# A change to a kernel

A Trainium2 kernel in Tile for eight cores. Each change is traced through the code before it is run; then its result is given, and at the end why.

## The inputs

From the reference program:

~~~python
D_MODEL = 1024
BATCH = 1
SEQ = 1024
DEPTH = 1
SSD_EXPAND = 2
SSD_INNER = SSD_EXPAND * D_MODEL
SSD_HEAD_DIM = 64
SSD_HEADS = SSD_INNER // SSD_HEAD_DIM
SSD_GROUPS = 4
SSD_HEADS_PER_GROUP = SSD_HEADS // SSD_GROUPS
SSD_STATE = 128
SSD_CONV = 4
SSD_CHUNK = 128
SSD_CONV_DIM = SSD_INNER + 2 * SSD_GROUPS * SSD_STATE
POOL_WINDOWS = (2, 4, 8, 16)
POOL_GROUPS = len(POOL_WINDOWS)
POOL_WIDTH = D_MODEL
POOL_GROUP_DIM = POOL_WIDTH // POOL_GROUPS
FFN_HIDDEN = 2816
FFN_CONV = 3
N_BRANCHES = 2
N_MOD = 6
EPS = 1e-6
IN_WIDTH = SSD_INNER + SSD_CONV_DIM + SSD_HEADS + POOL_WIDTH + N_BRANCHES * D_MODEL
kernel_name = "hybrid_ssd_pool_convglu_adaln_block"
_first_inputs = setup_float32
_narrow_inputs = setup_float32
~~~

The reference program's inputs, by name, type and shape, before any split over the cores:

~~~text
x: bfloat16 [1, 1024, 1024]
c: bfloat16 [1, 1024]
w_ada: bfloat16 [1, 1024, 6144]
b_ada: bfloat16 [1, 6144]
g_norm1: bfloat16 [1, 1024]
w_in: bfloat16 [1, 1024, 8224]
ssd_conv_w: bfloat16 [1, 4, 3072]
ssd_conv_b: bfloat16 [1, 3072]
ssd_dt_bias: bfloat16 [1, 32]
ssd_a_log: bfloat16 [1, 32]
ssd_d: bfloat16 [1, 32]
g_ssd_norm: bfloat16 [1, 2048]
w_ssd_out: bfloat16 [1, 2048, 1024]
w_pool_grp: bfloat16 [1, 4, 256, 256]
pool_scale: bfloat16 [1, 1024]
w_pool_out: bfloat16 [1, 1024, 1024]
w_out: bfloat16 [1, 1024, 1024]
g_norm2: bfloat16 [1, 1024]
w_ffn_in: bfloat16 [1, 1024, 5632]
ffn_conv_w: bfloat16 [1, 3, 2816]
ffn_conv_b: bfloat16 [1, 2816]
w_ffn_out: bfloat16 [1, 2816, 1024]
g_final: bfloat16 [1024]
~~~

## The kernel

This version passes the check below. Parts that the changes do not touch are left out, as marked.

~~~python
from contextlib import ExitStack
import numpy as np
import ml_dtypes
import concourse.bass as bass
import concourse.tile as tile
from concourse.libnrt import ArmIdentity, get_dma_mask_from_physical
from concourse import mybir
BF = mybir.dt.bfloat16
F32 = mybir.dt.float32
ALU = mybir.AluOpType
ACTF = mybir.ActivationFunctionType
GROUPS = [list(range(8))]
EPS = 1e-6
NW = 31
def input_shard_spec():
    return {}
def _tables():
    i = np.arange(128)
    ident = np.eye(128, dtype=np.float32)
    tri = (i[:, None] <= i[None, :]).astype(np.float32)
    sel = np.zeros((128, 32), np.float32)
    for s in range(3):
# ... lines 23 to 25 left out
    for r in range(8):
        w = 2 ** (r // 2 + 1)
        d = i[None, :] - i[:, None]
        inw = ((d >= 0) & (d < w)).astype(np.float32)
        cnt = np.minimum(i + 1, w).astype(np.float32)
        band[r, :, 0] = inw / cnt[None, :] - ident
        band[r, :, 1] = inw / w - ident
        dp = d + 128
        band[r, :, 2] = ((dp >= 0) & (dp < w)).astype(np.float32) / w
    return consts, band.reshape(8 * 128, 384).astype(ml_dtypes.bfloat16)
def kernel(tc: tile.TileContext, ins: dict, outs: list) -> None:
    nc = tc.nc
    V, S, T, G, Q = nc.vector, nc.scalar, nc.tensor, nc.gpsimd, nc.sync
# ... lines 39 to 41 left out
    band_d = nc.inline_tensor(band_np, name="band_tab")
    pid = nc.partition_id()
    grp = pid // 2
    par = pid % 2
    def xchg(dst, src, pattern, repeat, behind=None):
        with tc.collective(replica_groups=GROUPS, shared_outs=[dst], sems=1) as cc:
            if behind is not None:
                order_ins(cc.barrier_signals[0], behind.ins)
            (rs,) = cc.sems
            kw = {"repeat": pattern} if repeat else {"rearrange": pattern}
            inc = cc.remote_dma_broadcast_einops(dst, src, remote_sem=rs, **kw)
            cc.wait_inc(rs, inc, acquire=[dst])
            return cc.last_trigger
    def after(dma, trig):
        tc.add_manual_dep(
            dma.ins,
            trig.ins.name,
            mybir.DependencyInfo(mybir.DependencyClass.Sync, mybir.DependencyReason.DATA),
            reason="behind the exchange on the DMA engines",
        )
    def arms(engines):
        for arm in tc.SwitchCoreId(engines):
            mates = [ArmIdentity(int(arm) // 8 * 8 + j, n=512) for j in range(8)]
            yield arm, arm.logical % 8, {m.logical % 8: m.pa for m in mates}
    def order(later, first):
        order_ins(later.ins, first.ins)
    def order_ins(later, first):
        tc.add_manual_dep(
            later,
            first.name,
            mybir.DependencyInfo(mybir.DependencyClass.NoSync, mybir.DependencyReason.DATA),
            reason="queue order",
        )
    with (
# ... lines 76 to 79 left out
        tc.psum_pool(name="pC", bufs=2) as pC,
        tc.psum_pool(name="pD", bufs=1) as pD,
    ):
        es1 = ExitStack()
        c1 = es1.enter_context(tc.sbuf_pool(name="c1", bufs=1))
        t1 = es1.enter_context(tc.sbuf_pool(name="t1", bufs=2))
        def wtile(shape, name, dt=BF):
            return wt.tile(shape, dt, name=name, tag="w")
        def psA(name="psa"):
            return pA.tile([128, 512], F32, name=name, tag="a")
        rot = [0]
        def psR(name):
            i = rot[0] % 7
            rot[0] += 1
            pool, tag = ((pA, "a"), (pB, "b"), (pA, "a"), (pC, "c"), (pA, "a"), (pB, "b"), (pC, "c"))[i]
            return pool.tile([128, 512], F32, name=name, tag=tag)
        wi = ins["w_in"][0].rearrange("(k p) n -> p k n", p=128)
        wada_v = ins["w_ada"][0].rearrange("(p k) n -> p k n", k=8)
        c_sb = cs.tile([128, 8], BF, name="c_sb")
        S.dma_start(out=c_sb[:], in_=ins["c"][0].rearrange("(p k) -> p k", k=8))
        xt = [wtile([128, 2, 1024], "xt%d" % q) for q in range(4)]
        def load_x(c):
            return Q.dma_start(out=xt[c // 2][:, c % 2, :], in_=ins["x"][0, 128 * c : 128 * c + 128, :])
        for c in range(2):
            load_x(c)
        wada0 = wtile([128, 8, 256], "wada0")
        Q.dma_start(out=wada0[:], in_=wada_v[:, :, bass.ds(pid * 256, 256)])
        bada0 = cs.tile([1, 256], BF, name="bada0")
        Q.dma_start(out=bada0[:], in_=ins["b_ada"][:, bass.ds(pid * 256, 256)])
        for c in range(2, 4):
            load_x(c)
        wxs = wtile([128, 8, 256], "wxs")
        Q.dma_start(out=wxs[:, :, 0:128], in_=wi[:, :, bass.ds(pid * 256 + 2048, 128)])
        consts = cs.tile([128, 288], BF, name="consts")
        G.dma_start(out=consts[:], in_=consts_d[:, :])
        rows0 = cs.tile([8, 128], BF, name="rows0")
        G.dma_start(out=rows0[:], in_=ins["g_norm1"][0].rearrange("(k c) -> k c", c=128))
        rows1 = cs.tile([32, 128], BF, name="rows1")
        V.memset(rows1[:], 0.0)
        cw = ins["ssd_conv_w"][0]
        cb = ins["ssd_conv_b"][0]
        G.dma_start(
            out=rows1[0:8, :],
            in_=cw[:, 0:2048].rearrange("k (r b c) -> k r b c", r=8, c=128)[:, bass.ds(pid, 1), :, :],
        )
        G.dma_start(
            out=rows1[8:12, :],
            in_=cw[:, 2048:3072].rearrange("k (g c) -> k g c", c=128)[:, bass.ds(par * 4 + grp, 1), :],
        )
        G.dma_start(out=rows1[16:18, :], in_=cb[0:2048].rearrange("(r b c) -> r b c", r=8, c=128)[bass.ds(pid, 1), :, :])
        G.dma_start(
            out=rows1[18:19, :], in_=cb[2048:3072].rearrange("(g c) -> g c", c=128)[bass.ds(par * 4 + grp, 1), :]
        )
        base_e = cs.tile([128, 4], F32, name="base_e")
        V.memset(base_e[:], 2.718281828459045)
        sc = cs.tile([128, 8], BF, name="sc")
        S.activation(sc[:], c_sb[:], ACTF.Silu)
        ident = consts[:, 0:128]
        tri = cs.tile([128, 128], F32, name="tri")
        i_tri = V.tensor_copy(tri[:], consts[:, 128:256])
        sel = consts[0:96, 256:288]
        c512 = cs.tile([128, 1], BF, name="c512")
        V.memset(c512[:], 1.0 / 512)
        ones_bf = cs.tile([128, 128], BF, name="ones_bf")
        V.memset(ones_bf[:], 1.0)
        tribig = cs.tile([128, 128], BF, name="tribig")
        V.tensor_scalar(out=tribig[:], in0=tri[:], scalar1=-1.0e30, scalar2=1.0e30, op0=ALU.mult, op1=ALU.add)
        warm_src = c1.tile([128, 512], BF, name="warm_src")
        V.memset(warm_src[:], 0.0)
        ones_f = cs.tile([128, 128], F32, name="ones_f")
        V.memset(ones_f[:], 1.0)
        mhalf = cs.tile([128, 4], F32, name="mhalf")
        V.memset(mhalf[:], -0.5)
        eps_t = cs.tile([128, 1], F32, name="eps_t")
        V.memset(eps_t[:], EPS)
        i_snd = []
        def warm(n, behind=None):
            ps = pD.tile([128, 512], F32, name="warm", tag="d")
            for _ in range(n):
                i = T.matmul(ps[:], warm_src[:, 0:128], warm_src[:], start=True, stop=True)
                if behind is not None:
                    order(i, behind)
            return i
        def mod_part(parts, tag):
            ps = psA("mod")
            for j, (w, col, bt, bc_) in enumerate(parts):
                for k in range(8):
                    T.matmul(ps[:, j : j + 1], w[:, k, col : col + 128], sc[:, k : k + 1], start=(k == 0), stop=False)
                T.matmul(ps[:, j : j + 1], bt[0:1, bc_ : bc_ + 128], ones_bf[0:1, 0:1], start=False, stop=True)
            n = len(parts)
            snd = cs.tile([128, n], F32, name="msnd" + tag)
            i_snd.append(V.tensor_copy(snd[:], ps[:, 0:n]))
            rcv = cs.tile([128, 8, n], F32, name="mrcv" + tag)
            return snd, rcv
        warm(10)
        msnd0, mrcv0 = mod_part([(wada0, 128 * j, bada0, 128 * j) for j in range(2)], "0")
        trig0 = xchg(mrcv0[:], msnd0[:], "R p f -> S p R f", True)
        mod0 = mrcv0[:].rearrange("p r f -> p (r f)")
        after(Q.dma_start(out=wxs[:, :, 128:256], in_=wi[:, :, bass.ds(pid * 256 + 2176, 128)]), i_snd[0])
        for c in range(4, 8):
            load_x(c)
        wBC = wtile([128, 8, 128], "wBC")
        Q.dma_start(out=wBC[:], in_=wi[:, :, bass.ds(par * 512 + grp * 128 + 4096, 128)])
        wdt = c1.tile([128, 8, 4], BF, name="wdt")
        Q.dma_start(out=wdt[:], in_=wi[:, :, bass.ds(pid * 4 + 5120, 4)])
        raw = [wtile([128, 2, 1024], "raw%d" % q) for q in range(2)]
        wz = wtile([128, 8, 256], "wz")
        Q.dma_start(out=wz[:], in_=wi[:, :, bass.ds(pid * 256, 256)])
        band = c1.tile([128, 3, 128], BF, name="band")
        Q.dma_start(out=band[:], in_=band_d[bass.ds(pid * 128, 128), :])
        wada1 = [wtile([128, 8, 256], "wada%d" % (q + 1)) for q in range(2)]
        for q in range(2):
            Q.dma_start(out=wada1[q][:], in_=wada_v[:, :, bass.ds(pid * 512 + (2048 + 256 * q), 256)])
        bada1 = cs.tile([1, 512], BF, name="bada1")
        Q.dma_start(out=bada1[:], in_=ins["b_ada"][:, bass.ds(pid * 512 + 2048, 512)])
        wpl = wtile([128, 8, 128], "wpl")
        Q.dma_start(out=wpl[:], in_=wi[:, :, bass.ds(pid * 128 + 5152, 128)])
        wgt = wtile([128, 8, 256], "wgt")
        Q.dma_start(out=wgt[:, :, 128:256], in_=wi[:, :, bass.ds(pid * 128 + 7200, 128)])
        Q.dma_start(out=wgt[:, :, 0:128], in_=wi[:, :, bass.ds(pid * 128 + 6176, 128)])
        uT = [wtile([128, 2, 1024], "uT%d" % q) for q in range(4)]
        x_own = cs.tile([128, 1024], BF, name="x_own")
        Q.dma_start(out=x_own[:], in_=ins["x"][0, bass.ds(pid * 128, 128), :])
        pr = psA("rowsT")
        T.matmul(pr[:, 0:8], rows0[:], consts[0:8, 0:8], start=True, stop=True)
        g1c = cs.tile([128, 8], F32, name="g1c")
        i_g1c = V.tensor_copy(g1c[:], pr[:, 0:8])
        i_msnd0 = i_snd[0]
        a1 = cs.tile([128, 8], F32, name="a1")
        V.scalar_tensor_tensor(out=a1[:], in0=mod0[:, 8:16], scalar=1.0, in1=g1c[:], op0=ALU.add, op1=ALU.mult)
        s1 = mod0[:, 0:8]
        T_last = [None]
        def uT_k(k):
            return uT[k // 2][:, k % 2, :]
        ssq = cs.tile([128, 9], F32, name="ssq")
        rs1 = cs.tile([128, 8], F32, name="rs1")
        diag = c1.tile([128, 8, 128], BF, name="diag", tag="diag")
        sz = c1.tile([128, 2, 1024], BF, name="sz")
        junk2 = sz[:].rearrange("p b l -> p (b l)")
        def norm_sq(c, eng):
            src = xt[c // 2][:, c % 2, :]
            if eng == "a":
                return S.activation(junk2[:, 0:1024], src, ACTF.Square, accum_out=ssq[:, c : c + 1])
            return V.scalar_tensor_tensor(
                out=junk2[:, 1024:2048], in0=src, scalar=1.0, in1=src, op0=ALU.mult, op1=ALU.mult,
                accum_out=ssq[:, c : c + 1],
            )
        def norm_sq_split(c):
            src = xt[c // 2][:, c % 2, :]
            S.activation(junk2[:, 0:512], src[:, 0:512], ACTF.Square, accum_out=ssq[:, c : c + 1])
            V.scalar_tensor_tensor(
                out=junk2[:, 1024:1536], in0=src[:, 512:1024], scalar=1.0, in1=src[:, 512:1024], op0=ALU.mult,
                op1=ALU.mult, accum_out=ssq[:, 8:9],
            )
            V.tensor_tensor(out=ssq[:, c : c + 1], in0=ssq[:, c : c + 1], in1=ssq[:, 8:9], op=ALU.add)
        def norm_rs(c0, c1_):
            hs = slice(c0, c1_)
            ve = t1.tile([128, 4], F32, name="ve")
            n = c1_ - c0
            V.tensor_scalar(out=ve[:, 0:n], in0=ssq[:, hs], scalar1=1.0 / 1024, scalar2=EPS, op0=ALU.mult, op1=ALU.add)
            ip = G.tensor_tensor(out=rs1[:, hs], in0=ve[:, 0:n], in1=mhalf[:, 0:n], op=ALU.pow)
            for c in range(c0, c1_):
                idg = V.tensor_scalar(out=diag[:, c, :], in0=ident, scalar1=rs1[:, c : c + 1], scalar2=None, op0=ALU.mult)
            return ip, idg
        def make_uT(half):
            ev = {}
            for k in range(8):
                ps = psR("xT")
                for i in range(4):
                    c = 4 * half + i
                    T.matmul(
                        ps[:, 128 * i : 128 * i + 128],
                        xt[c // 2][:, c % 2, 128 * k : 128 * k + 128],
                        diag[:, c, :],
                        start=True,
                        stop=True,
                    )
                dst = uT_k(k)[:, 512 * half : 512 * half + 512]
                if k % 2 == 0:
                    ev["a"] = S.activation(dst, ps[:], ACTF.Identity, bias=s1[:, k : k + 1], scale=a1[:, k : k + 1])
                else:
                    ev["v"] = V.tensor_scalar(
                        out=dst, in0=ps[:], scalar1=a1[:, k : k + 1], scalar2=s1[:, k : k + 1], op0=ALU.mult, op1=ALU.add
                    )
            return ev
        norm_sq(0, "a")
        norm_sq(1, "v")
        norm_sq(2, "a")
        norm_rs(0, 2)
        norm_sq_split(3)
        ipow, idg = norm_rs(2, 4)
        order(i_g1c, i_msnd0)
        order(i_tri, i_msnd0)
        lates = [G.dma_start(
            out=rows1[20:22, :],
            in_=ins["g_ssd_norm"][0].rearrange("(r b c) -> r b c", r=8, c=128)[bass.ds(pid, 1), :, :],
        )]
        sd4 = cs.tile([128, 4], BF, name="sd4")
        lates.append(G.dma_start(out=sd4[:], in_=ins["ssd_d"][:, bass.ds(pid * 4, 4)].partition_broadcast(128)))
        db4 = cs.tile([128, 4], BF, name="db4")
        lates.append(G.dma_start(out=db4[:], in_=ins["ssd_dt_bias"][:, bass.ds(pid * 4, 4)].partition_broadcast(128)))
        al4 = cs.tile([128, 4], BF, name="al4")
        lates.append(G.dma_start(out=al4[:], in_=ins["ssd_a_log"][:, bass.ds(pid * 4, 4)].partition_broadcast(128)))
        for d in lates:
            order(d, ipow)
        ev = {}
        for q in range(2):
            for kk in range(4):
                ps = psR("xT")
                for j in range(2):
                    k = 2 * kk + j
                    for i in range(2):
                        c = 2 * q + i
                        T_last[0] = T.matmul(
                            ps[:, 256 * j + 128 * i : 256 * j + 128 * i + 128],
                            xt[c // 2][:, c % 2, 128 * k : 128 * k + 128],
                            diag[:, c, :],
                            start=True,
                            stop=True,
                        )
                for j in range(2):
                    k = 2 * kk + j
                    dst = uT_k(k)[:, 256 * q : 256 * q + 256]
                    src = ps[:, 256 * j : 256 * j + 256]
                    if j == 0:
                        ev["a"] = S.activation(dst, src, ACTF.Identity, bias=s1[:, k : k + 1], scale=a1[:, k : k + 1])
                    else:
                        ev["v"] = V.tensor_scalar(
                            out=dst, in0=src, scalar1=a1[:, k : k + 1], scalar2=s1[:, k : k + 1], op0=ALU.mult, op1=ALU.add
                        )
            if q == 0:
                warm(3, T_last[0])
        for c in range(4, 8):
            order(norm_sq(c, "av"[c % 2]), ev["av"[c % 2]])
        ipow, _ = norm_rs(4, 8)
        pr1 = psA("rowsT1")
        T.matmul(pr1[:, 0:32], rows1[:], consts[0:32, 0:32], start=True, stop=True)
        colT = cs.tile([128, 32], F32, name="colT")
        V.tensor_copy(colT[:], pr1[:, 0:32])
        gcol = cs.tile([128, 2], BF, name="gcol")
        V.tensor_copy(gcol[:], colT[:, 20:22])
        def proj(ps, w, col, half, k0=0, k1=8):
            first = None
            for k in range(k0, k1):
                i = T.matmul(
                    ps[:],
                    w[:, k, col : col + 128],
                    uT_k(k)[:, 512 * half : 512 * half + 512],
                    start=(k == 0),
                    stop=(k == 7),
                )
                first = first or i
            T_last[0] = i
            return first
        post = [c1.tile([128, 1024], BF, name="post%d" % q) for q in range(2)]
        bcp = c1.tile([128, 2, 1024], BF, name="bcp")
        post += [bcp[:, 0, :], bcp[:, 1, :]]
        def tapcol(blk, k):
            i = k * 2 + blk if blk < 2 else 8 + k
            return colT[:, i : i + 1]
        silus = []
        prs = []
        i_ln = []
        def conv_pair(blks, half):
            o = 512 * half
            accs, raws = [], []
            for blk in blks:
                ps = psR("proj")
                w, col = ((wxs, 128 * blk) if blk < 2 else (wBC, 128 * (blk - 2)))
                prs.append((proj(ps, w, col, half), T_last[0]))
                rw = raw[blk // 2][:, blk % 2, :]
                S.copy(rw[:, o : 512 + o], ps[:])
                acc = t1.tile([128, 512], F32, name="acc", bufs=3)
                i = G.tensor_scalar(
                    out=acc[:], in0=rw[:, o : 512 + o], scalar1=tapcol(blk, 3), scalar2=colT[:, 16 + blk : 17 + blk], op0=ALU.mult, op1=ALU.add
                )
                order(i, ipow)
                accs.append(acc)
                raws.append(rw)
            return lambda: conv_rest(blks, half, o, accs, raws)
        def conv_rest(blks, half, o, accs, raws):
            for k in (2, 1, 0):
                d = 3 - k
                lo = d if half == 0 else 0
                for blk, rw, acc in zip(blks, raws, accs):
                    i = V.scalar_tensor_tensor(
                        out=acc[:, lo:512],
                        in0=rw[:, o + lo - d : o + 512 - d],
                        scalar=tapcol(blk, k),
                        in1=acc[:, lo:512],
                        op0=ALU.mult,
                        op1=ALU.add,
                    )
                    order(i, ev1["v"])
            for blk, acc in zip(blks, accs):
                dst = post[blk][:, o : o + 512] if blk < 2 else bcp[:, bass.ds(par, 1), o : o + 512]
                src = acc[:] if blk < 2 else acc[:].unsqueeze(1)
                silus.append(S.activation(dst, src, ACTF.Silu))
        dx = cs.tile([128, 8, 4], F32, name="dx")
        dt = cs.tile([128, 32], F32, name="dt")
        nda = cs.tile([128, 8, 4], F32, name="nda")
        nac = cs.tile([128, 64], F32, name="nac")
        etot = cs.tile([128, 32], F32, name="etot")
        dif = cs.tile([128, 32], F32, name="dif")
        dte = cs.tile([128, 32], F32, name="dte")
        spl = cs.tile([128, 3, 32], BF, name="spl")
        acT = cs.tile([96, 128], BF, name="acT")
        def dt_proj():
            ps = psA("dtp")
            for c in range(8):
                for k in range(8):
# ... lines 391 to 397 left out
            idx = V.tensor_tensor(
                out=dx[:],
                in0=ps[:, 0:32].rearrange("p (c h) -> p c h", h=4),
                in1=db4[:].unsqueeze(1).to_broadcast([128, 8, 4]),
                op=ALU.add,
            )
            i_ln.append(S.activation(dt[:].rearrange("p (c h) -> p c h", h=4), dx[:], ACTF.Softplus))
            order(i_ln[0], silus[-1])
            return idx
        a4 = cs.tile([128, 4], F32, name="a4")
        def dt_rest():
            V.tensor_tensor(
                out=nda[:],
                in0=dt[:].rearrange("p (c h) -> p c h", h=4),
                in1=a4[:].unsqueeze(1).to_broadcast([128, 8, 4]),
                op=ALU.mult,
            )
        def dt_acum():
            nda2 = nda[:].rearrange("p c h -> p (c h)")
            ps2 = psA("acp")
            i_acp = T.matmul(ps2[:, 0:32], tri[:], nda2, start=True, stop=True)
            order(i_acp, i_zp[1])
# ... lines 420 to 423 left out
            r1 = cs.tile([128, 32], F32, name="r1")
            V.tensor_tensor(out=r1[:], in0=nac[:, 0:32], in1=spl[:, 0, :], op=ALU.subtract)
            V.tensor_copy(spl[:, 1, :], r1[:])
            r2 = cs.tile([128, 32], F32, name="r2")
            V.tensor_tensor(out=r2[:], in0=r1[:], in1=spl[:, 1, :], op=ALU.subtract)
            V.tensor_copy(spl[:, 2, :], r2[:])
        def dt_split():
            ps3 = psA("act")
            i = T.matmul(ps3[0:96, 0:128], spl[:].rearrange("p a b -> p (a b)"), ident, start=True, stop=True)
            order(i, i_zp[3])
            V.tensor_copy(acT[:], ps3[0:96, 0:128])
        def z_block(b, half):
            ps = psR("proj")
            i = proj(ps, wz, 128 * b, half)
            order(i, prs[-1][1])
            i_zp.append(T_last[0])
            o = 512 * half
            silus.append(S.activation(sz[:, b, o : o + 512], ps[:], ACTF.Silu))
            if i_ln:
                order(silus[-1], i_ln[0])
        V_pid = pid
        c01 = conv_pair((0, 1), 0)
        c2_ = conv_pair((2,), 0)
# ... lines 447 to 453 left out
        with tc.collective(replica_groups=GROUPS, shared_outs=[bcp[:]], sems=1, alternate_barrier_sems=True) as cb2:
            for arm, rank, by_rank in arms([mybir.EngineType.Pool]):
                mask = get_dma_mask_from_physical(by_rank[rank].phys, by_rank[rank ^ 1].phys)
                cb2.remote_dma(
                    bcp[:, rank % 2, :],
                    bcp[:, rank % 2, :],
                    remote_sem=cb2.sems[0],
                    pid=by_rank[rank ^ 1].pnc,
                    routing_id=by_rank[rank ^ 1].rid,
                    dma_engine_mask=mask,
# ... lines 464 to 466 left out
        al4f = cs.tile([128, 4], F32, name="al4f")
        order(V.tensor_copy(al4f[:], al4[:]), idx)
        order(G.tensor_tensor(out=a4[:], in0=base_e[:], in1=al4f[:], op=ALU.pow), ipow)
        dd = c1.tile([128, 2, 128], BF, name="dd")
        dcol = cs.tile([128, 2], F32, name="dcol")
        for b in range(2):
            for h in range(2):
                i = V.tensor_copy(dcol[64 * h : 64 * h + 64, b : b + 1], sd4[64 * h : 64 * h + 64, 2 * b + h : 2 * b + h + 1])
                order(i, idx)
            V.tensor_scalar(out=dd[:, b, :], in0=ident, scalar1=dcol[:, b : b + 1], scalar2=None, op0=ALU.mult)
        dt_rest()
        conv_pair((0, 1), 1)()
        snd1 = c1.tile([128, 8, 2, 128], BF, name="snd1")
        rcv1 = cs.tile([128, 8, 2, 128], BF, name="rcv1")
        rcv2 = cs.tile([128, 8, 129], F32, name="rcv2")
        snd2 = c1.tile([128, 8, 129], F32, name="snd2")
        snd3 = c1.tile([128, 8, 128], BF, name="snd3")
        rcv3 = cs.tile([128, 8, 128], BF, name="rcv3")
        st = cs.tile([128, 4, 64], F32, name="st")
        stb = [cs.tile([128, 4, 64], BF, name="stb%d" % q) for q in range(2)]
        def ssd_pre(half):
            o = 512 * half
            p1b = psA("tpB")[:].bitcast(BF)
            BT = t1.tile([128, 4, 128], BF, name="BT")
            for i in range(4):
                T.transpose(p1b[:, 128 * i : 128 * i + 128], post[2][:, o + 128 * i : o + 128 * i + 128], ident)
            S.copy(BT[:].rearrange("p a b -> p (a b)"), p1b[:, 0:512])
            p3 = psA("cb")
            for i in range(4):
                sl = slice(o + 128 * i, o + 128 * i + 128)
                T.matmul(p3[:, 128 * i : 128 * i + 128], post[2][:, sl], post[3][:, sl], start=True, stop=True)
            cbm = t1.tile([128, 4, 128], BF, name="cbm")
            V.tensor_copy(cbm[:].rearrange("p c l -> p (c l)"), p3[:])
            p2b = psA("tpX")[:].bitcast(BF)
            for i in range(4):
                for b in range(2):
# ... lines 503 to 507 left out
            xdt = t1.tile([128, 4, 4, 64], BF, name="xdt")
# ... lines 509 to 514 left out
            xde = t1.tile([128, 4, 4, 64], BF, name="xde")
            return BT, xdt, xde, cbm
        def ssd_A1(c):
            tok = slice(128 * c, 128 * c + 128)
            bc = pB.tile([128, 4, 128], F32, name="bc", tag="b")
            for h in range(4):
# ... lines 521 to 527 left out
                )
            Cp = None
            if c > 0:
                E = t1.tile([128, 4, 128], BF, name="E")
                S.activation(E[:], bc[:], ACTF.Exp, scale=-1.0)
                Cp = t1.tile([128, 4, 128], BF, name="Cp")
                G.tensor_tensor(
                    out=Cp[:], in0=E[:], in1=post[3][:, tok].unsqueeze(1).to_broadcast([128, 4, 128]), op=ALU.mult
                )
            return bc, Cp
        def ssd_A2(c, pre, bc):
            BT, xdt, xde, cbm = pre
# ... lines 540 to 548 left out
            dec = t1.tile([128, 4, 128], BF, name="dec")
            for h in range(4):
                i_dec = S.activation(
                    dec[:, h, :], bc[:, h, :], ACTF.Exp, bias=nac[:, 4 * c + h : 4 * c + h + 1], scale=-1.0
                )
                order(i_dec, exps[1])
# ... lines 555 to 559 left out
            )
            return dec, i_mask
        def ssd_M(c, pre, dec):
            M = t1.tile([128, 4, 128], BF, name="M")
            V.tensor_tensor(
                out=M[:], in0=dec[:], in1=pre[3][:, c % 4, :].unsqueeze(1).to_broadcast([128, 4, 128]), op=ALU.mult
            )
            return M
        def ssd_B(c, pre, M, Cp):
            BT, xdt, xde, cbm = pre
            i = c % 4
            tok = slice(128 * c, 128 * c + 128)
            yb = pC.tile([128, 512], F32, name="yb", tag="c")
            last = None
            for b in range(2):
                T.matmul(
# ... lines 576 to 597 left out
            if c < 7:
                sp = pD.tile([128, 512], F32, name="sp", tag="d")
# ... lines 600 to 603 left out
                if c == 0:
                    V.tensor_copy(st[:], spv)
                else:
                    for h in range(4):
                        V.scalar_tensor_tensor(
# ... lines 609 to 612 left out
                            op0=ALU.mult,
                            op1=ALU.add,
                        )
                G.tensor_copy(stb[c % 2][:], st[:])
            yz = t1.tile([128, 2, 128], BF, name="yz")
# ... lines 618 to 620 left out
            sq = t1.tile([128, 2, 128], BF, name="sq")
# ... lines 622 to 624 left out
            )
            return yb, sq, i_s2, last
        i_ss = []
        def ssd_C(c, yb, sq, *_):
            for b in range(2):
                last = T.matmul(yb[:, 256:257], sq[:, b, :], c512[:], start=(b == 0), stop=(b == 1))
            i_ss.append(S.copy(snd2[:, c, 128:129], yb[:, 256:257]))
            return last
        ptok = c1.tile([128, 8, 128], BF, name="ptok", tag="diag")
        def gate_units(q, half, dst):
            hold = {}
            def first(behind):
                hold["ps"] = psA("gate")
                order(proj(hold["ps"], wgt, 128 * q, half, 0, 4), behind)
            def second(behind):
                order(proj(hold["ps"], wgt, 128 * q, half, 4, 8), behind)
                i = S.activation(
                    dst[:, 4 * half : 4 * half + 4], hold["ps"][:].rearrange("p (c l) -> p c l", l=128), ACTF.Tanh, scale=0.5
                )
                return i
            return [first, second]
        def ptok_units(half):
            hold = {}
            def part(i0):
                if i0 == 0:
                    hold["ps"] = psA("ptok")
                ps = hold["ps"]
                for i in range(i0, i0 + 2):
# ... lines 653 to 661 left out
                if i0 == 2:
                    S.copy(ptok[:, 4 * half : 4 * half + 4, :], ps[:].rearrange("p (c l) -> p c l", l=128))
            return [lambda: part(0), lambda: part(2)]
        def band_unit(half):
            ps = psA("pool")
            for i in range(4):
                c = 4 * half + i
                T.matmul(
                    ps[:, 128 * i : 128 * i + 128], ptok[:, c, :], band[:, 0 if c == 0 else 1, :], start=True, stop=(c == 0)
                )
                if c > 0:
                    T.matmul(ps[:, 128 * i : 128 * i + 128], ptok[:, c - 1, :], band[:, 2, :], start=False, stop=True)
            V.tensor_copy(snd1[:, 4 * half : 4 * half + 4, 1, :], ps[:].rearrange("p (c l) -> p c l", l=128))
# ... lines 675 to 687 left out
        def fill(c):
            if plan[c]:
                u, held = plan[c].pop(0)
                u(i_bc[c]) if held else u()
        z_block(1, 0)
        dt_acum()
# ... lines 694 to 697 left out
        exps = [
            S.activation(etot[:], nac[:, 32:64], ACTF.Exp, scale=-1.0),
            S.activation(dte[:], dif[:], ACTF.Exp),
        ]
        for e in exps:
# ... lines 703 to 711 left out
        for c in range(8):
# ... lines 713 to 716 left out
            if c == 6:
                m16 = cs.tile([128, 32], BF, name="m16")
                i_m16 = V.tensor_copy(m16[:], mod1)
                prm = psA("modT")
                i_mt = T.matmul(prm[0:32, 0:128], m16[:], ident, start=True, stop=True)
                mrow = cs.tile([32, 128], BF, name="mrow")
                V.tensor_scalar(out=mrow[:], in0=prm[0:32, 0:128], scalar1=0.5, scalar2=None, op0=ALU.mult)
                order(i_mt, i_bc[5])
                order(i_m16, st_B[4][2])
# ... lines 726 to 731 left out
            M = ssd_M(c, pre[c // 4], dec)
# ... lines 733 to 746 left out
        wpg = wtile([128, 4, 2, 256], "wpg")
        after(Q.dma_start(out=wpg[:], in_=ins["w_pool_grp"][0].rearrange("g (i p) n -> p g i n", p=128)), i_bcp)
        wpo = []
        for q in range(4):
# ... lines 751 to 763 left out
        rows2 = cs.tile([128, 128], BF, name="rows2")
        rows3 = cs.tile([128, 128], BF, name="rows3")
        V.memset(rows2[:], 0.0)
        V.memset(rows3[:], 0.0)
        for k in range(3):
            after(Q.dma_start(out=rows2[22 * k : 22 * k + 22, :], in_=ins["ffn_conv_w"][0, k].rearrange("(i c) -> i c", c=128)), trig1)
        after(Q.dma_start(out=rows2[66:88, :], in_=ins["ffn_conv_b"][0].rearrange("(i c) -> i c", c=128)), trig1)
        after(Q.dma_start(out=rows3[0:8, :], in_=ins["g_norm2"][0].rearrange("(k c) -> k c", c=128)), trig1)
        after(Q.dma_start(out=rows3[8:16, :], in_=ins["pool_scale"][0].rearrange("(k c) -> k c", c=128)), trig1)
        wfg, wfv, wfo = [], [], []
        wf = ins["w_ffn_in"][0].rearrange("(k p) n -> p k n", p=128)
        def load_wfg(q0, q1, trig=None):
            for q in range(q0, q1):
                t = wtile([128, 8, 256], "wfg%d" % q)
                d = Q.dma_start(out=t[:], in_=wf[:, :, 2816 + 256 * q : 3072 + 256 * q])
                if trig is not None:
                    after(d, trig)
                wfg.append(t)
        load_wfg(0, 5)
        gates_d = nc.dram_tensor("gate_rows", [32, 128], BF)
        i_gd = Q.dma_start(out=gates_d[:, :], in_=mrow[:])
        gate1b = cs.tile([128, 1024], BF, name="gate1b")
        gate2b = cs.tile([128, 1024], BF, name="gate2b")
        for t, r in ((gate1b, 0), (gate2b, 24)):
            d = Q.dma_start(
                out=t[:], in_=gates_d[r : r + 8, :].rearrange("(o r) c -> o (r c)", o=1).partition_broadcast(128)
            )
            after(d, i_gd if r == 0 else trig3)
        load_wfg(5, 11, trig3)
        es1.close()
# ... lines 794 to 796 left out
        gfin = c2.tile([128, 1024], BF, name="gfin")
        after(Q.dma_start(out=gfin[:], in_=ins["g_final"].rearrange("(o d) -> o d", o=1).partition_broadcast(128)), trig3)
        pr2 = psA("rowsT")
        T.matmul(pr2[:, 0:128], rows2[:], ident, start=True, stop=True)
        T.matmul(pr2[:, 128:256], rows3[:], ident, start=True, stop=True)
        fcol = cs.tile([128, 88], F32, name="fcol")
        V.tensor_copy(fcol[:], pr2[:, 0:88])
        g2col = cs.tile([128, 16], F32, name="g2col")
        V.tensor_copy(g2col[:], pr2[:, 128:144])
        psc = g2col[:, 8:16]
        a2 = cs.tile([128, 8], F32, name="a2")
        V.scalar_tensor_tensor(out=a2[:], in0=mod1[:, 16:24], scalar=1.0, in1=g2col[:, 0:8], op0=ALU.add, op1=ALU.mult)
        s2 = mod1[:, 8:16]
        pb = c2.tile([128, 8, 128], BF, name="pb")
        for half in range(2):
            ps = psA("pg")
            for jj in range(4):
                j = 4 * half + jj
# ... lines 815 to 830 left out
        vs = cs.tile([128, 4, 1], F32, name="vs")
        i_vs = V.scalar_tensor_tensor(
            out=vs[:], in0=rv[:, :, 0, 128:129], scalar=EPS, in1=rv[:, :, 1, 128:129], op0=ALU.add, op1=ALU.add
        )
        rsg4 = cs.tile([128, 4], F32, name="rsg4")
        i_pow = G.tensor_tensor(out=rsg4[:], in0=vs[:].rearrange("p g o -> p (g o)"), in1=mhalf[:], op=ALU.pow)
        cx.wait_inc(cx.sems[2], inc3, acquire=[rcv3[:]])
        esx.close()
        dg4 = c2.tile([128, 4, 128], BF, name="dg4")
        rsg = c2.tile([128, 4, 128], BF, name="rsg")
        psg = [pB.tile([128, 512], F32, name="rsgB", tag="b"), pC.tile([128, 512], F32, name="rsgC", tag="c")]
        order(i_vs, i_pb)
        for g in range(4):
            i_dg4 = V.tensor_scalar(out=dg4[:, g, :], in0=ident, scalar1=rsg4[:, g : g + 1], scalar2=None, op0=ALU.mult)
        i_rg = []
        def rsg_mm():
            for g in range(4):
                i_rg.append(T.matmul(psg[g // 2][:, 128 * (g % 2) : 128 * (g % 2) + 128], ones_bf[:], dg4[:, g, :], start=True, stop=True))
                order(i_rg[-1], i_yb2[0])
                if g % 2:
                    S.copy(
                        rsg[:, g - 1 : g + 1, :].rearrange("p g l -> p (g l)"), psg[g // 2][:, 0:256]
                    )
        i_yb2 = [None]
        mb_ = c2.tile([128, 22 * 128], BF, name="mb", tag="sA")
        mb = mb_[:, 0:2048].bitcast(F32).rearrange("p (a b) -> p a b", b=128)
        for half in range(2):
            ps = psA("yb2")
            for jj in range(4):
                j = 4 * half + jj
# ... lines 861 to 873 left out
            i_mb = V.scalar_tensor_tensor(
# ... lines 875 to 877 left out
                in1=ps[:].rearrange("p (c l) -> p c l", l=128),
                op0=ALU.add,
                op1=ALU.mult,
            )
        yn_ = c2.tile([128, 22 * 128], BF, name="yn", tag="sB")
# ... lines 883 to 895 left out
        mT = c2.tile([128, 8, 128], BF, name="mT")
        for half in range(2):
            ps = psA("ya")
            for jj in range(4):
                j = 4 * half + jj
# ... lines 901 to 908 left out
            ga = t2.tile([128, 4, 128], F32, name="ga")
            V.scalar_tensor_tensor(
# ... lines 911 to 913 left out
                in1=ps[:].rearrange("p (c l) -> p c l", l=128),
                op0=ALU.add,
                op1=ALU.mult,
            )
            V.tensor_tensor(
                out=mT[:, 4 * half : 4 * half + 4, :], in0=ga[:], in1=mb[:, 4 * half : 4 * half + 4, :], op=ALU.add
            )
        h1b = c2.tile([128, 1024], BF, name="h1b")
        h1 = c2.tile([128, 1024], F32, name="h1")
        ssh = cs.tile([128, 3], F32, name="ssh")
# ... lines 924 to 926 left out
        for hh, (n0, n1) in enumerate(pieces):
            ps = psA("mix")
            sl = slice(n0, n1)
            po = ps[:, 0 : n1 - n0]
# ... lines 931 to 933 left out
            junk = t2.tile([128, 512], BF, name="junkA")
            i_sq = S.activation(junk[:, 0 : n1 - n0], po, ACTF.Square, accum_out=ssh[:, hh : hh + 1])
            i_h1b.append(S.copy(h1b[:, sl], po) if hh == 1 else V.tensor_copy(h1b[:, sl], po))
            h1src.append((sl, po))
        for q in range(11):
            t = wtile([128, 8, 256], "wfv%d" % q)
            after(Q.dma_start(out=t[:], in_=wf[:, :, 256 * q : 256 * q + 256]), trig3)
            wfv.append(t)
        wfo = []
        def load_wfo(i0, i1, trig):
            for i in range(i0, i1):
                hh, q = i // 6, i % 6
                n = 4 if q < 5 else 2
                t = wtile([128, 4, 512], "wfo%d" % i)
                d = Q.dma_start(
# ... lines 949 to 952 left out
                )
                after(d, trig)
                wfo.append(t)
        load_wfo(0, 5, trig3)
        def rs_of(ss, name):
            v1 = cs.tile([128, 1], F32, name=name + "v")
            V.tensor_tensor(out=v1[:], in0=ss[:, 0:1], in1=ss[:, 1:2], op=ALU.add)
            v2 = cs.tile([128, 1], F32, name=name + "w")
            V.tensor_scalar(out=v2[:], in0=v1[:], scalar1=1.0 / 1024, scalar2=EPS, op0=ALU.mult, op1=ALU.add)
            v3 = cs.tile([128, 1], F32, name=name + "u")
            i3 = V.tensor_scalar(out=v3[:], in0=ss[:, 2:3], scalar1=1.0 / 1024, scalar2=v2[:], op0=ALU.mult, op1=ALU.add)
            r = cs.tile([128, 1], F32, name=name + "r")
            G.tensor_tensor(out=r[:], in0=v3[:], in1=mhalf[:, 0:1], op=ALU.pow)
            return r, i3
        warm_ps = psR("warm")
        for _ in range(3):
# ... lines 969 to 973 left out
        dg2 = cs.tile([128, 128], BF, name="dg2")
        V.tensor_scalar(out=dg2[:], in0=ident, scalar1=rs2[:], scalar2=None, op0=ALU.mult)
        vT = c2.tile([128, 8, 128], BF, name="vT")
        for half in range(2):
            ps = psA("vT")
            for i in range(4):
                k = 4 * half + i
                T.matmul(ps[:, 128 * i : 128 * i + 128], h1b[:, 128 * k : 128 * k + 128], dg2[:], start=True, stop=True)
            for i in range(4):
                k = 4 * half + i
                if half == 0:
                    S.activation(
                        vT[:, k, :], ps[:, 128 * i : 128 * i + 128], ACTF.Identity, bias=s2[:, k : k + 1], scale=a2[:, k : k + 1]
                    )
                else:
                    V.tensor_scalar(
                        out=vT[:, k, :],
# ... lines 991 to 993 left out
                        op0=ALU.mult,
                        op1=ALU.add,
                    )
        for sl, po in h1src:
            order(S.copy(h1[:, sl], po), i_h1b[1])
        NB = 22
        gbuf = c2.tile([128, NB, 130], BF, name="gbuf")
        act = c2.tile([128, 22 * 128], BF, name="act", tag="sA")[:].rearrange("p (a b) -> p a b", b=128)
        sil = c2.tile([128, 22 * 128], BF, name="sil", tag="sB")[:].rearrange("p (a b) -> p a b", b=128)
        hrcv = c2.tile([128, 9, 2 * NB], BF, name="hrcv")
        V.memset(hrcv[:, 0, :], 0.0)
        for i0 in range(0, NB, 4):
# ... lines 1006 to 1018 left out
            fa = t2.tile([128, 4, 128], F32, name="fa")
            for i in range(n):
                ii = i0 + i
                G.tensor_scalar(
# ... lines 1023 to 1026 left out
                    op0=ALU.mult,
                    op1=ALU.add,
                )
                for k in (1, 0):
                    V.scalar_tensor_tensor(
# ... lines 1032 to 1035 left out
                        op0=ALU.mult,
                        op1=ALU.add,
                    )
            S.activation(sil[:, i0 : i0 + n, 2:128], fa[:, 0:n, 2:128], ACTF.Silu)
        hsnd = cs.tile([128, NB, 2], BF, name="hsnd")
        V.tensor_copy(hsnd[:], gbuf[:, :, 128:130])
        trigh = xchg(hrcv[:, 1:9, :], hsnd[:].rearrange("p i t -> p (i t)"), "R p f -> S p R f", True, i_pow)
        V.tensor_copy(gbuf[:, :, 0:2], hrcv[:, bass.ds(pid, 1), :].rearrange("p o (i t) -> p (o i) t", t=2))
        fe = cs.tile([128, NB, 2], F32, name="fe")
        ft = cs.tile([128, NB, 2], F32, name="ft")
        def bc2(k):
            return fcol[:, 22 * k : 22 * k + 22].unsqueeze(2).to_broadcast([128, NB, 2])
        V.tensor_tensor(out=fe[:], in0=gbuf[:, :, 2:4], in1=bc2(2), op=ALU.mult)
        V.tensor_tensor(out=fe[:], in0=fe[:], in1=bc2(3), op=ALU.add)
# ... lines 1050 to 1073 left out
        h2 = c2.tile([128, 1024], F32, name="h2", tag="sC")
        ssf = cs.tile([128, 3], F32, name="ssf")
        fin = c2.tile([128, 1024], BF, name="fin")
        hg = c2.tile([128, 1024], BF, name="hg")
# ... lines 1078 to 1080 left out
        with tc.collective(replica_groups=GROUPS, shared_outs=[t[:] for t in orc], sems=7) as cc:
            for hh, (n0, n1) in enumerate(pieces):
# ... lines 1083 to 1092 left out
                junk = t2.tile([128, 512], BF, name="junkA")
# ... lines 1094 to 1125 left out
~~~

## The check

Each version is built for the chip and then run in the instruction-level simulator with its race detector on. The run must end, and the outputs must be finite and agree with the reference within bounds. A version can fail by a data race, a semaphore race, a deadlock, NaN or inf, wrong values, a read of memory that it has not written, or a refusal by the build. The simulator fills memory that was never written with NaN and refuses most reads of bytes that still belong to an earlier tile. Tile gives a tile its slot at its first write; tiles of one tag take their slots in the order in which the code first writes them, while other ready work may be reordered; a deadlock over slots is found when the kernel is built.

## Change 1, to the kernel above

~~~diff
--- before.py
+++ after.py
@@ -109,7 +109,6 @@
         for c in range(2, 4):
             load_x(c)
         wxs = wtile([128, 8, 256], "wxs")
-        Q.dma_start(out=wxs[:, :, 0:128], in_=wi[:, :, bass.ds(pid * 256 + 2048, 128)])
         consts = cs.tile([128, 288], BF, name="consts")
         G.dma_start(out=consts[:], in_=consts_d[:, :])
         rows0 = cs.tile([8, 128], BF, name="rows0")
@@ -175,7 +174,7 @@
         msnd0, mrcv0 = mod_part([(wada0, 128 * j, bada0, 128 * j) for j in range(2)], "0")
         trig0 = xchg(mrcv0[:], msnd0[:], "R p f -> S p R f", True)
         mod0 = mrcv0[:].rearrange("p r f -> p (r f)")
-        after(Q.dma_start(out=wxs[:, :, 128:256], in_=wi[:, :, bass.ds(pid * 256 + 2176, 128)]), i_snd[0])
+        after(Q.dma_start(out=wxs[:], in_=wi[:, :, bass.ds(pid * 256 + 2048, 256)]), i_snd[0])
         for c in range(4, 8):
             load_x(c)
         wBC = wtile([128, 8, 128], "wBC")
@@ -211,33 +210,27 @@
         T_last = [None]
         def uT_k(k):
             return uT[k // 2][:, k % 2, :]
-        ssq = cs.tile([128, 9], F32, name="ssq")
+        ssq = cs.tile([128, 10], F32, name="ssq")
         rs1 = cs.tile([128, 8], F32, name="rs1")
         diag = c1.tile([128, 8, 128], BF, name="diag", tag="diag")
         sz = c1.tile([128, 2, 1024], BF, name="sz")
         junk2 = sz[:].rearrange("p b l -> p (b l)")
-        def norm_sq(c, eng):
-            src = xt[c // 2][:, c % 2, :]
+        def norm_sq(c, eng, lo=0, hi=1024, col=None):
+            col = c if col is None else col
+            src = xt[c // 2][:, c % 2, lo:hi]
             if eng == "a":
-                return S.activation(junk2[:, 0:1024], src, ACTF.Square, accum_out=ssq[:, c : c + 1])
+                return S.activation(
+                    junk2[:, 0 : hi - lo], src, ACTF.Square, scale=1.0 / 32, accum_out=ssq[:, col : col + 1]
+                )
             return V.scalar_tensor_tensor(
-                out=junk2[:, 1024:2048], in0=src, scalar=1.0, in1=src, op0=ALU.mult, op1=ALU.mult,
-                accum_out=ssq[:, c : c + 1],
-            )
-        def norm_sq_split(c):
-            src = xt[c // 2][:, c % 2, :]
-            S.activation(junk2[:, 0:512], src[:, 0:512], ACTF.Square, accum_out=ssq[:, c : c + 1])
-            V.scalar_tensor_tensor(
-                out=junk2[:, 1024:1536], in0=src[:, 512:1024], scalar=1.0, in1=src[:, 512:1024], op0=ALU.mult,
-                op1=ALU.mult, accum_out=ssq[:, 8:9],
-            )
-            V.tensor_tensor(out=ssq[:, c : c + 1], in0=ssq[:, c : c + 1], in1=ssq[:, 8:9], op=ALU.add)
+                out=junk2[:, 1024 : 1024 + hi - lo], in0=src, scalar=1.0 / 1024, in1=src, op0=ALU.mult, op1=ALU.mult,
+                accum_out=ssq[:, col : col + 1],
+            )
         def norm_rs(c0, c1_):
             hs = slice(c0, c1_)
-            ve = t1.tile([128, 4], F32, name="ve")
-            n = c1_ - c0
-            V.tensor_scalar(out=ve[:, 0:n], in0=ssq[:, hs], scalar1=1.0 / 1024, scalar2=EPS, op0=ALU.mult, op1=ALU.add)
-            ip = G.tensor_tensor(out=rs1[:, hs], in0=ve[:, 0:n], in1=mhalf[:, 0:n], op=ALU.pow)
+            if c0 == 2:
+                V.tensor_tensor(out=ssq[:, hs], in0=ssq[:, hs], in1=ssq[:, 8:10], op=ALU.add)
+            ip = G.tensor_scalar(out=rs1[:, hs], in0=ssq[:, hs], scalar1=EPS, scalar2=-0.5, op0=ALU.add, op1=ALU.pow)
             for c in range(c0, c1_):
                 idg = V.tensor_scalar(out=diag[:, c, :], in0=ident, scalar1=rs1[:, c : c + 1], scalar2=None, op0=ALU.mult)
             return ip, idg
@@ -264,9 +257,10 @@
             return ev
         norm_sq(0, "a")
         norm_sq(1, "v")
-        norm_sq(2, "a")
-        norm_rs(0, 2)
-        norm_sq_split(3)
+        _, idg = norm_rs(0, 2)
+        for c in (2, 3):
+            norm_sq(c, "a", 0, 512)
+            order(norm_sq(c, "v", 512, 1024, c + 6), idg)
         ipow, idg = norm_rs(2, 4)
         order(i_g1c, i_msnd0)
         order(i_tri, i_msnd0)
@@ -312,7 +306,7 @@
         for c in range(4, 8):
             order(norm_sq(c, "av"[c % 2]), ev["av"[c % 2]])
         ipow, _ = norm_rs(4, 8)
-        pr1 = psA("rowsT1")
+        pr1 = pD.tile([128, 512], F32, name="rowsT1", tag="d")
         T.matmul(pr1[:, 0:32], rows1[:], consts[0:32, 0:32], start=True, stop=True)
         colT = cs.tile([128, 32], F32, name="colT")
         V.tensor_copy(colT[:], pr1[:, 0:32])
~~~

### Trace

1. The diff in order.
   - The early `Q.dma_start` into `wxs[:, :, 0:128]` is removed.
   - The later load now fills all of `wxs` (256 columns from `pid * 256 + 2048`), still behind `i_snd[0]`.
   - `ssq` grows from 9 to 10 F32 columns.
   - `norm_sq` gains `lo`, `hi`, `col`, and scales by 1/32 on Scalar or 1/1024 on Vector.
   - `norm_sq_split` goes. `norm_rs` loses `ve` and the `mhalf` operand, gains an add when `c0 == 2`, and uses one `G.tensor_scalar` with add and pow.
   - The sequence for chunks 0 to 3 is reordered, with an `order` edge on `idg`.
   - `pr1` moves from pool pA, tag "a", to pool pD, tag "d".

2. `wxs` contents. The old halves began at columns 2048 and 2176 plus `pid * 256`, each 128 wide. The new load covers 2048 to 2303, the same bytes. For pid 7 it ends at 1792 + 2304 = 4096, where the `wBC` columns begin. Every byte that `proj` reads through `col = 128 * blk` plus 128, blocks 0 and 1, is written by this one DMA. Source and destination are both [128, 8, 256].

3. Does the later first write of `wxs` change the slot order of tag "w"? The order before was xt0, wada0, xt1, wxs, xt2, xt3, wBC. Now xt0 comes from `load_x(0)`, wada0 next, xt1 from `load_x(2)`, then `wxs` at the deferred DMA, then xt2 from `load_x(4)`. The sequence is identical, and seven tiles are well below `NW = 31`. No slot moves.

4. Can the wait on the Sync queue close a cycle? The DMA waits for `i_snd[0]`, a Vector copy of a PSUM tile fed by `wada0`, `bada0`, `sc` and `ones_bf`. The first two are loaded earlier on Q, `c_sb` comes on the Scalar queue, and `ones_bf` is a memset. Nothing behind the wait feeds it. In the code, chunks 4 to 7 already stood behind a DMA with this same dependency.

5. Values in `norm_sq`. Scalar evaluates Square(x * 1/32) = x²/1024 and accumulates into column `col`. Vector evaluates (x * 1/1024) * x, also x²/1024. Chunks 0 and 1 fill columns 0 and 1 whole. For c = 2, Scalar takes elements 0 to 511 into column 2 and Vector takes 512 to 1023 into column 2 + 6 = 8. For c = 3 the columns are 3 and 9. Chunks 4 to 7 use the defaults. So each column holds a mean or half of one, and 10 columns cover index 9.

6. Is the sum over halves complete, and added once? `norm_rs(2, 4)` has `hs` = 2:4 and adds `ssq[:, 8:10]`, pairing 2 with 8 and 3 with 9. `norm_rs(0, 2)` and `norm_rs(4, 8)` skip the add, and their columns are full means. The removed `1.0 / 1024` factor is thus inside the squares for every call. All writers of columns 8 and 9 precede the add in the code, so Tile's dependency tracking supplies the cross-engine wait on columns 2 and 3 and the Vector wait on 8 and 9.

7. The new Gpsimd operation. Input is `ssq[:, hs]` in SBUF, output `rs1[:, hs]` in SBUF, both F32, widths 2, 2 and 4. It gives (mean + 1e-6) to the power -0.5, the old formula. No PSUM operand appears, which satisfies the Trainium skill's PSUM rule that GpSimd cannot touch that memory. Two-op `tensor_scalar` with mult and add runs on Gpsimd in `conv_pair`, and pow runs there as `tensor_tensor`. Is pow as the second op with an immediate legal? The Trainium skill does not say. The printed lines contain no contrary rule, so this stays a small residual risk of a build refusal. The base is positive, so NaN is excluded.

8. Scratch writes. Scalar writes `junk2[:, 0:1024]` for chunk 0 and `0:512` for chunks 2 and 3. Vector writes `1024:2048`, then `1024:1536`. The two engines stay in disjoint halves of `sz`. Repeated writes per half are by one engine, and the later `sz` writes by Scalar Silu are tracked through the same tile. No junk value is read before those writes.

9. The edge `order(norm_sq(c, "v", 512, 1024, c + 6), idg)`. `idg` is the Vector `diag[:, 1, :]` write, needing `rs1` from Gpsimd, which needs columns 0 and 1. Those come from `norm_sq(0, "a")` and `norm_sq(1, "v")`, neither ordered behind anything here. Vector therefore pauses for a Gpsimd result, and that Gpsimd result needs no later Vector work. `eps_t` and the memsets are earlier. The second `idg` rebinds after the loop, and `order` had already captured the first. `ipow` is still a Gpsimd instruction, so the `order(d, ipow)` edges on the Gpsimd queue keep their meaning, and the edges on `a4` and conv do too.

10. `diag` consumers. The q = 0 transposes use `diag` 0 and 1, and q = 1 uses 2 and 3. Each slice is written by the loop in `norm_rs` from its own `rs1` column. The removed `ve` had no other printed reader, and `mhalf` remains defined for `rs_of` and `rsg4`.

11. `pr1` in pD, tag "d", one buffer. Before it come `warm(10)` and `warm(3, T_last[0])`. Those matmuls write a tile nobody reads, so the slot frees when they finish. `pr1` is written by one matmul with start=True on columns 0 to 31, and read by `V.tensor_copy(colT[:], pr1[:, 0:32])`, which frees it. The next printed "d" tile is `sp` in `ssd_B`, first written far later.

12. Could that single slot deadlock? The matmul needs `rows1`, including the `lates` DMA of rows 20 to 21, ordered behind the `norm_rs(2, 4)` pow. That pow needs x chunks 2 and 3 only. Neither needs tag "d" again. `colT` then waits on nothing from `sp`. The move takes a tile off pA, whose rotation with `psR` stays in code order. Its size is [128, 512] F32, one bank, as `warm` and `sp` have, so PSUM space is unchanged.

13. Weighing. The riskiest new access is the in-place add of `ssq[:, 8:10]` onto `ssq[:, 2:4]`. It is closed by `col = c + 6` for c in (2, 3) and by its place after both loops. The one-slot move of `pr1` is closed by the `colT` copy. What remains is legality of the immediate pow on Gpsimd, on which no printed line raises an objection. A pass is forecast.

Verdict before the run: it passes the check (chance of passing: 89 in 100).

### Result

The version was refused by the build.

~~~text
AssertionError: tensor_scalar on nc.gpsimd: op0=add and op1=pow must each be one of bypass, add, subtract, mult, max, min, is_equal, is_gt, is_ge, is_le, is_lt, the Pool engine's TENSOR_SCALAR op set (neuron-cc: NCC_IXCG966 "Instruction engine check failed (Pool)"; a bit-vector op pair is a Vector-engine-only form there, NCC_IBIR766). not_equal and the bit-vector ops run on nc.vector.tensor_scalar; divide, pow, mod and abs_max on neither engine's tensor_scalar
~~~

## Trying a fix

Step 7 left the pow's legality open; the message decides it. In `norm_rs`, the change's new `G.tensor_scalar` passes `op0=ALU.add, op1=ALU.pow`. Add is in the Pool op set that the assertion prints; pow is not, and Vector's `tensor_scalar` refuses it too. The fault is the opcode form, not the immediate -0.5 or the base. The refused line serves all three calls, (0, 2), (2, 4) and (4, 8). The repair can add EPS with an allowed pair and raise to -0.5 by `G.tensor_tensor`, the form that `a4`, `rsg4` and `rs_of` use, with `mhalf` as exponent. Putting the EPS step on Gpsimd keeps the change's removal of the Vector scaling step. Every other printed pow is already a `tensor_tensor`.

~~~diff
--- before.py
+++ after.py
@@ -231,5 +231,8 @@
             if c0 == 2:
                 V.tensor_tensor(out=ssq[:, hs], in0=ssq[:, hs], in1=ssq[:, 8:10], op=ALU.add)
-            ip = G.tensor_scalar(out=rs1[:, hs], in0=ssq[:, hs], scalar1=EPS, scalar2=-0.5, op0=ALU.add, op1=ALU.pow)
+            n = c1_ - c0
+            ve = t1.tile([128, 4], F32, name="ve")
+            G.tensor_scalar(out=ve[:, 0:n], in0=ssq[:, hs], scalar1=1.0, scalar2=EPS, op0=ALU.mult, op1=ALU.add)
+            ip = G.tensor_tensor(out=rs1[:, hs], in0=ve[:, 0:n], in1=mhalf[:, 0:n], op=ALU.pow)
             for c in range(c0, c1_):
                 idg = V.tensor_scalar(out=diag[:, c, :], in0=ident, scalar1=rs1[:, c : c + 1], scalar2=None, op0=ALU.mult)
~~~

The mult and add pair is in the printed Pool set and already runs in `conv_pair`; the pow returns to its earlier form. Widths 2, 2 and 4 fit `ve` and `mhalf`. The `ve` tile takes the same two-buffer space as before the change, and Tile orders add, pow and slot reuse. `ip` is still the pow, so later edges hold. The remaining risk is a second fault hidden by the refusal, in the new chunk order or in the move of `pr1`. Chance of passing: 90 in 100.

The patched version passed the check.

The run confirms that the build accepts the mult and add pair on Pool with immediates, and that the values, races and slots hold; the patched version was not run on a chip. The patch cures the fault and adds no order edge. It gives up the single Gpsimd instruction and the removal of `ve` and the `mhalf` operand. No other printed place needs mending. "with `mhalf` as exponent" fits `rsg4` and `rs_of`; `a4` raises `base_e` to `al4f`.

## Why change 1 failed

An ALU op is legal per engine and per instruction form, and the build's message is the source of the rule: an op that Pool's `tensor_tensor` takes may be refused by its `tensor_scalar`. The refusal depends on no schedule, shape or value. Before the change, the add of `EPS` was a Vector mult and add into `ve`, and the power was a separate Pool `tensor_tensor` that took its exponent from a tile of -0.5, which kept these lines legal.

On a chip. The build refuses this version, so no program exists and nothing reaches a chip.

The trace in hindsight. Step 7 went wrong. It reached the right line and asked "Is pow as the second op with an immediate legal?", then rated it "a small residual risk" because "The printed lines contain no contrary rule". The absence of a rule was taken as near permission. Its support, that "Two-op `tensor_scalar` with mult and add runs on Gpsimd in `conv_pair`", shows only mult and add. Step 13 repeated the open point and still forecast a pass.

The printed code gave a strong hint, though not the rule. Each printed `ALU.pow` of the passing kernel is a `G.tensor_tensor`, and tiles such as `mhalf` and `base_e` are filled with constants to serve as its operands. `mhalf`, a tile of one constant exponent, would hardly be needed if an immediate `pow` were accepted.

Step 4 is loose: in saying that chunks 4 to 7 "already stood behind" the waiting DMA, it passes over the first half of `wxs`, which newly waits on `i_snd[0]`. No cycle follows, since nothing feeding `i_snd[0]` reads `wxs`. Step 12 is wrong that the `norm_rs(2, 4)` pow needs "x chunks 2 and 3 only": the new edges on `idg` put the Vector halves of chunks 2 and 3 behind `norm_rs(0, 2)`, so chunks 0 and 1 come first as well. That makes no cycle, and the patched version, which keeps these edges and the move of `pr1`, passed. Step 13 speaks of "both loops" before the add, where the diff has one loop over chunks 2 and 3.

To carry over. When a change moves an ALU op into another instruction form on the same engine, check that op against that form's own op set; `pow` working in Pool `tensor_tensor` says nothing for `tensor_scalar`. A constant tile kept only as the operand of one op is a sign that the immediate form may be refused.
